# A change to a kernel

A Trainium2 kernel in Tile for eight cores. Each change is traced through the code before it is run; then its result is given, and at the end why.

## The inputs

From the reference program:

~~~python
D_MODEL = 1024
BATCH = 1
SEQ = 512
DEPTH = 2
GRID_W = 64
GLA_HEADS = 4
GLA_DK = 64
GLA_DV = 128
GLA_RANK = 16
GLA_TAU = 16.0
GLA_CHUNK = 64
NA_HEADS = 8
NA_DH = 64
WIN_H = 8
WIN_W = 16
Q_BLOCK_W = 16
K_BLOCK_W = 32
N_EXPERTS = 32
N_GROUPS = 4
EXPERTS_PER_GROUP = N_EXPERTS // N_GROUPS
TOP_K = 2
D_EXPERT = 512
MOE_BLOCK = 128
GLA_QK_W = GLA_HEADS * GLA_DK
GLA_V_W = GLA_HEADS * GLA_DV
NA_W = NA_HEADS * NA_DH
MIX_W = GLA_V_W + NA_W
IN_W = 2 * GLA_QK_W + 2 * GLA_V_W + 2 * GLA_RANK + 3 * NA_W
EPS = 1e-6
NEG = -1e30
kernel_name = "hybrid_gla_natten_grouped_moe_encoder"
_drawn_inputs = setup_float32
def setup_float32(seed: int = 0) -> dict:
    key = jax.random.key(0)
    ks = jax.random.split(key, 20)
    nrm = lambda k, s: jax.random.normal(k, s, jnp.float32)
    D = D_MODEL
    return {
        "x": nrm(ks[0], (BATCH, SEQ, D)),
        "c": nrm(ks[1], (BATCH, D)),
        "w_ada": nrm(ks[2], (DEPTH, D, 6 * D)) * (0.5 * D ** -0.5),
        "b_ada": nrm(ks[3], (DEPTH, 6 * D)) * 0.02,
        "attn_norm": 1.0 + 0.05 * nrm(ks[4], (DEPTH, D)),
        "ffn_norm": 1.0 + 0.05 * nrm(ks[5], (DEPTH, D)),
        "w_in": nrm(ks[6], (DEPTH, D, IN_W)) * D ** -0.5,
        "gla_gate_w": nrm(ks[7], (DEPTH, 2, GLA_RANK, GLA_QK_W)) * GLA_RANK ** -0.5,
        "gla_gate_b": 0.1 * nrm(ks[8], (DEPTH, 2, GLA_QK_W)),
        "gla_out_norm": 1.0 + 0.05 * nrm(ks[9], (DEPTH, GLA_DV)),
        "na_q_norm": 1.0 + 0.05 * nrm(ks[10], (DEPTH, NA_DH)),
        "na_k_norm": 1.0 + 0.05 * nrm(ks[11], (DEPTH, NA_DH)),
        "na_rpb": 0.02 * nrm(ks[12], (DEPTH, NA_HEADS, 2 * WIN_H - 1, 2 * WIN_W - 1)),
        "w_out": nrm(ks[13], (DEPTH, MIX_W, D)) * MIX_W ** -0.5,
        "router_w": nrm(ks[14], (D, N_EXPERTS)) * D ** -0.5,
        "router_b": 0.01 * nrm(ks[15], (N_EXPERTS,)),
        "w1": nrm(ks[16], (DEPTH, N_EXPERTS, D, D_EXPERT)) * D ** -0.5,
        "w3": nrm(ks[17], (DEPTH, N_EXPERTS, D, D_EXPERT)) * D ** -0.5,
        "w2": nrm(ks[18], (DEPTH, N_EXPERTS, D_EXPERT, D)) * D_EXPERT ** -0.5,
    }
def setup_float32(seed=0):
    import zlib
    import numpy as np
    out = dict(_drawn_inputs(seed))
    spreads = {}
    factors = {'na_q_norm': 8.0, 'na_k_norm': 4.388, 'na_rpb': 8.0}
    for name, (base, spread) in spreads.items():
        noise = np.random.default_rng([zlib.crc32(name.encode()), seed]).standard_normal(out[name].shape)
        drawn = base * np.exp(spread * noise) if base else spread * noise
        out[name] = __import__('jax').numpy.asarray(drawn.astype(out[name].dtype))
    for name, factor in factors.items():
        out[name] = (out[name] * factor).astype(out[name].dtype)
    return out
def setup_inputs():
    return {k: jnp.asarray(v).astype(jnp.bfloat16) for k, v in setup_float32(0).items()}
~~~

## The kernel

This version passes the check below. Parts that the changes do not touch are left out, as marked.

~~~python
import numpy as np
import ml_dtypes
import concourse.bass as bass
from concourse import mybir
F32 = mybir.dt.float32
BF = mybir.dt.bfloat16
U16 = mybir.dt.uint16
FP = mybir.dt.float16
ACTF = mybir.ActivationFunctionType
ALU = mybir.AluOpType
AX = mybir.AxisListType
RG = [list(range(8))]
C = 64
I32 = mybir.dt.int32
EPS = 1e-6
NEG = -1e30
BLK = [0, 8, 24, 32]
def input_shard_spec():
    eight = ("core_a", "core_b", "hbm")
    return {
        "gla_gate_w": (None, None, None, ("core_a", "core_b")),
        "gla_gate_b": (None, None, ("core_a", "core_b")),
        "na_rpb": (None, eight, None, None),
        "w1": (None, eight, None, None),
        "w3": (None, eight, None, None),
        "w2": (None, eight, None, None),
    }
# ... lines 28 to 39 left out
    same = (a // 64) == (b // 64)
# ... lines 41 to 65 left out
DUMP = None
def kernel(tc, ins, outs):
# ... lines 68 to 72 left out
    with st:
        EN = mybir.EngineType
        st.enter_context(tc.manual_schedule(engines={EN.PE, EN.Activation, EN.DVE, EN.SP, EN.Pool}))
# ... lines 76 to 78 left out
        sb = st.enter_context(tc.sbuf_pool(name="sb", bufs=1))
        ps = st.enter_context(tc.psum_pool(name="ps", bufs=7))
        pw = st.enter_context(tc.psum_pool(name="pw", bufs=1))
        def T(shape, dt=F32, tag=None, bufs=None, name=None):
            return sb.tile(list(shape), dt, tag=tag or name, name=name or tag, bufs=bufs)
        def PS(name="b", dt=F32):
            return ps.tile([128, 512 if dt == F32 else 1024], dt, tag="b", name=name)
        def dump(nm, ap):
            if DUMP is not None and nm in DUMP:
                dd = nc.dram_tensor("d_" + nm, list(ap.shape), ap.dtype)
                sp.dma_start(out=dd[tuple(slice(None) for _ in ap.shape)], in_=ap)
        def mm(out, lhsT, rhs, start, stop, **kw):
            return pe.matmul(out, lhsT, rhs, start=start, stop=stop, skip_group_check=True, **kw)
        wmz = T([128, 512], BF, name="wmz")
        dve.memset(wmz[:], 0.0)
        wps = pw.tile([128, 512], F32, name="wps")
        def warm(n):
            for _ in range(n):
                mm(wps[:], wmz[:, 0:128], wmz[:], True, True)
# ... lines 98 to 102 left out
        def CC(k):
            return cst[:, coff[k][0]:coff[k][1]]
        ident, ones = CC("ident"), CC("ones")
        def gate(dma, on):
            tc.add_manual_dep(dma.ins, on.ins.name, mybir.DependencyInfo(mybir.DependencyClass.Sync, mybir.DependencyReason.DATA), reason="load order")
        pend = []
        def ld(out, in_):
            d = sp.dma_start(out=out, in_=in_)
            while pend:
                gate(d, pend.pop())
            return d
        def after(inst):
            pend[:] = [inst]
        zt = T([16, 64], BF, name="zt")
        pool.memset(zt[:], 0.0)
        rpb = [nc.dram_tensor(f"rpbpad{l}", [16, 64], BF) for l in range(2)]
# ... lines 119 to 121 left out
        def load_wada(l, part):
            n, off = ((256, 0), (512, 2048))[part]
            w = T([128, 8, n], BF, tag=f"wada{part}")
            src = ins["w_ada"][l].rearrange("(p k) c -> p k c", p=128)
            for h in range(2 + 2 * part):
                q = 4 - 2 * part
                ld(w[:, q * h:q * h + q], src[:, q * h:q * h + q, bass.ds(pid * n + off, n)])
            return w
# ... lines 130 to 142 left out
        def load_win_b(l, w):
            src = ins["w_in"][l].rearrange("(k p) c -> p k c", p=128)
            hg = (pid // 2) * 64
            w["fm"] = T([128, 8, 4, 128], BF, tag="wfm")
            ld(w["fm"][:, :, 2, 0:64], src[:, :, bass.ds(pid * 64 + 1568, 64)])
            ld(w["fm"][:, :, 2, 64:128], src[:, :, bass.ds(pid * 64 + 2080, 64)])
            ld(w["fm"][:, :, 3, 0:64], src[:, :, bass.ds(pid * 64 + 1024, 64)])
            ld(w["fm"][:, :, 3, 64:128], src[:, :, bass.ds(pid * 64 + 2592, 64)])
            ld(w["zv"][:, :, 128:192], src[:, :, bass.ds(pid * 64 + 512, 64)])
            ld(w["zv"][:, :, 192:256], src[:, :, bass.ds(hg + 256, 64)])
            ld(w["fm"][:, :, 0, 0:64], src[:, :, bass.ds(hg, 64)])
        def dup_win(w):
            for h in range(2):
                pool.tensor_copy(w["fm"][:, :, 1, 64 * h:64 * h + 64], w["zv"][:, :, 192:256])
            pool.tensor_copy(w["fm"][:, :, 0, 64:128], w["fm"][:, :, 0, 0:64])
        def load_wout(l):
            big = T([128, 4, 4, 1024], BF, tag="w2b", name="wout")
            w = big[:, 0:2].rearrange("p a k c -> p (a k) c")
            for h in range(2):
                src = ins["w_out"][l, h * 512:(h + 1) * 512].rearrange("(s p) c -> p s c", p=64)
                for g in range(4):
                    ld(w[h * 64:h * 64 + 64, 2 * g:2 * g + 2], src[:, 2 * g:2 * g + 2])
            return w
        def load_mats(l, ws, *which):
            for e, i in which:
                nm = ("w1", "w3", "w2")[i]
                n = (8, 8, 4)[i]
                if nm not in ws:
                    ws[nm] = T([128, 4, n, 4096 // n], BF, tag=nm + "b", name=nm)
                src = ins[nm][l, e].rearrange("(k p) c -> p k c", p=128)
                for h in range(4):
                    q = n // 4
                    ld(ws[nm][:, e, q * h:q * h + q], src[:, q * h:q * h + q])
# ... lines 176 to 192 left out
        def bcast(out, in_, **kw):
            with tc.collective(replica_groups=RG, shared_outs=[out], sems=1) as cc:
                (r,) = cc.sems
                inc = cc.remote_dma_broadcast_einops(out, in_, remote_sem=r, **kw)
                cc.wait_inc(r, inc, acquire=[out])
# ... lines 198 to 204 left out
        for t in range(4):
            junk = T([128, 1024], BF, tag="f2", bufs=8, name="junk")
            if t % 2 == 0:
                act.activation(junk[:], xtok[:, t], ACTF.Square, accum_out=ss4[:, t:t + 1])
            else:
                dve.scalar_tensor_tensor(junk[:], xtok[:, t], 1.0, xtok[:, t], ALU.mult, ALU.mult, accum_out=ss4[:, t:t + 1])
        ce = T([128, 8], F32, name="ce")
        act.activation(ce[:], cT[:], ACTF.Exp, scale=-1.0)
        dve.tensor_scalar(ce[:], ce[:], 1.0, None, ALU.add)
        dve.reciprocal(ce[:], ce[:])
        cact = T([128, 8], FP, name="cact")
        dve.tensor_tensor(cact[:], ce[:], cT[:], ALU.mult)
        rs4 = T([128, 4], F32, name="rs4")
        rsqrt(nc, act, rs4[:], ss4[:], 1.0 / 1024, EPS)
        xn = T([128, 4, 1024], FP, tag="g8", bufs=4, name="xn")
        for t in range(4):
            dve.tensor_scalar(xn[:, t], xtok[:, t], rs4[:, t:t + 1], None, ALU.mult)
# ... lines 222 to 224 left out
        def hp_group(k2):
            hp = PS("hp", FP)
            for k in (2 * k2, 2 * k2 + 1):
                for t in range(4):
                    o = (k % 2) * 512 + t * 128
                    pe.transpose(hp[:, o:o + 128], xn[:, t, k * 128:(k + 1) * 128], idh[:])
                hps.append(hp[:, (k % 2) * 512:(k % 2) * 512 + 512])
        def mod_send(m):
            bcast(m[1][:], m[0][:], repeat="R p j -> S p R j")
        def mod_mv(l, w, part, go=True):
# ... lines 235 to 240 left out
            i_ = dve.tensor_copy(ms[:], mp[:, 0:n])
            mod = T([128, 8, n], F32, tag=f"mod{part}", bufs=2)
            if not go:
                return (ms, mod), i_
            mod_send((ms, mod))
            return mod, i_
        def mod_post(l, part, mod):
            n = (2, 4)[part]
            mv = mod[:].rearrange("p r j -> p (r j)")
            o = 48 * l + 16 * part
            dve.tensor_tensor(mv, mv, bcol[:, o:o + 8 * n], ALU.add)
            return mv
        def mod_a(l, mod):
            mv = mod_post(l, 0, mod)
            s1 = T([128, 8], F32, tag="s1", bufs=2)
            dve.scalar_tensor_tensor(s1[:], mv[:, 8:16], 1.0, vcol[:, 8 * l:8 * l + 8], ALU.add, ALU.mult)
            return dict(sh1=mv[:, 0:8], s1=s1)
        def mod_b(l, mod, d):
            mv = mod_post(l, 1, mod)
            d.update(g1=mv[:, 0:8], sh2=mv[:, 8:16], sc2=mv[:, 16:24], g2=mv[:, 24:32])
        def mod_c(l, d):
            s2 = T([128, 8], F32, tag="s2", bufs=2)
            dve.scalar_tensor_tensor(s2[:], d["sc2"], 1.0, vcol[:, 16 + 8 * l:24 + 8 * l], ALU.add, ALU.mult)
            wr = T([128, 8, 32], F32, tag="wr", bufs=2)
            pool.tensor_tensor(wr[:], rw32[:], s2[:].unsqueeze(2).to_broadcast([128, 8, 32]), ALU.mult)
            cp = PS("cp")
            for k in range(8):
                mm(cp[0:64, 0:32], d["sh2"][:, k:k + 1].to_broadcast([128, 64]), rw32[:, k, :], k == 0, k == 7)
            cvec = T([64, 32], F32, tag="cvec", bufs=2)
            dve.tensor_copy(cvec[:], cp[0:64, 0:32])
            d["s2"], d["wr"], d["cvec"] = s2, wr, cvec
        def prep_wz(w, l_, mid=lambda: None):
# ... lines 273 to 275 left out
            mid()
            lt = T([32, 8, 128], BF, tag="f2", bufs=8, name="lt")
            act.copy(lt[:], tp[0:32, :].rearrange("p (k c) -> p k c", k=8))
            for h in range(2):
# ... lines 280 to 282 left out
                if h == 0 or l_ == 1:
                    act.copy(w["zv"][:, 4 * h:4 * h + 4, 0:128], zp[:].rearrange("p (k c) -> p k c", k=4))
                else:
                    dve.tensor_copy(w["zv"][:, 4:8, 0:128], zp[:].rearrange("p (k c) -> p k c", k=4))
        mda, ia = mod_mv(0, wada0, 0)
# ... lines 288 to 302 left out
        for l in range(2):
            ld(rpb[l][0:15, 16:47], ins["na_rpb"][l, 0])
        xo_tok = T([64, 1024], BF, tag="f2", bufs=8, name="xo_tok")
        nam = T([128, 768], BF, tag="f2", bufs=8, name="nam")
        ld(nam[:], namd[:, :])
        ld(xo_tok[:], ins["x"][0, bass.ds(pid * 64, 64), :])
# ... lines 309 to 313 left out
        for l in range(2):
            bt = T([128, 8, 64], BF, tag="h1", bufs=10, name="biasT")
            for b in range(2):
                base = rpb[l][0:1, 8 * b:8 * b + 1]
                src = bass.AP(base.tensor, base.offset, [[64, 8], [1, 8], [1, 512]])
                ld(bt[64 * b:64 * b + 64].rearrange("p a c -> p (a c)"), src)
            biasT.append(bt)
        wadab0 = load_wada(0, 1)
        wout0 = load_wout(0)
        moe0 = {}
        load_mats(0, moe0, (0, 0), (0, 1), (1, 0), (1, 1))
        hT = T([128, 8, 512], FP, tag="g8", bufs=4, name="hT")
        for k in range(8):
            if k in (0, 1, 7):
                act.activation(hT[:, k, :], hps[k], ACTF.Identity, bias=mod0["sh1"][:, k:k + 1], scale=mod0["s1"][:, k:k + 1])
            else:
                dve.tensor_scalar(hT[:, k, :], hps[k], mod0["s1"][:, k:k + 1], mod0["sh1"][:, k:k + 1], ALU.mult, ALU.add)
        dup_win(win0)
        rw32 = T([128, 8, 32], F32, name="rw32")
        rbb = T([64, 32], F32, name="rbb")
        xT0 = T([128, 8, 64], F32, tag="xT", bufs=2)
        for l in range(2):
            b2 = T([128, 3, 256], BF, name=f"biasM{l}")
            for ty in range(3):
                pool.tensor_tensor(b2[:, ty].rearrange("p (b k c) -> p k b c", b=4, k=8),
                                   biasT[l][:, :, [16, 8, 0][ty]:[16, 8, 0][ty] + 32].rearrange("p k (b c) -> p k b c", b=4),
                                   nam[:].rearrange("p (a k b c) -> p a k b c", a=3, k=8, b=4)[:, ty], ALU.add)
            biasT[l] = b2
        pool.tensor_copy(rw32[:], rwb[:])
        md = {}
        def gap0():
            warm(3)
            mod_b(0, md["b0"], mod0)
            xp = PS("xp", BF)
            for k in range(8):
                pe.transpose(xp[:, k * 64:(k + 1) * 64], xo_tok[:, k * 128:(k + 1) * 128], ident[0:64, 0:64])
            act.copy(xT0[:], xp[:, 0:512].rearrange("p (k t) -> p k t", k=8))
            rbp = PS("rbp")
            mm(rbp[0:64, 0:32], ones[0:1, 0:64], rbrow[:], True, True)
            dve.tensor_copy(rbb[:], rbp[0:64, 0:32])
            mod_c(0, mod0)
            warm(1)
        def mid0():
            md["b0"], _ = mod_mv(0, wadab0, 1)
        def gap1():
            warm(3)
            mod_b(1, md["b1"][1], mod1)
            mod_c(1, mod1)
            warm(4)
        def mixer(l, hT, w, bt, gap, hook, mid, hook2):
            def fm(i):
                o = PS("fm")
                for k in ((0, 2, 1, 3, 4, 5, 7, 6) if l == 0 and i == 2 else range(8)):
                    rhs = hT[:, k, :]
                    if i >= 2:
                        rhs = rhs.rearrange("p (r b c) -> p b r c", r=8, b=8)
                    mm(o[:], w["fm"][:, k, i, :], rhs, k == 0, k == (6 if l == 0 and i == 2 else 7))
                return o
            nap = fm(2)
# ... lines 373 to 375 left out
            for t in range(4):
                o = zv[t // 2][:, (t % 2) * 256:(t % 2) * 256 + 256]
                for k in range(8):
                    mm(o, hT[:, k, t * 128:(t + 1) * 128], w["zv"][:, k, :], k == 0, False)
                mm(o[:, 0:128], ones[0:1, 0:128], w["gb"][:], False, True)
            msp = PS("msp")
            mm(msp[:], CC("bd64"), sq[:], True, True)
            za = T([128, 512], F32, tag="f2", bufs=8, name="za")
            zh = [z[:].rearrange("p (t c) -> p t c", t=2)[:, :, 0:128] for z in zv]
            vh = [z[:].rearrange("p (t c) -> p t c", t=2)[:, :, 128:256].rearrange("p t (a c) -> p t a c", a=2) for z in zv]
            la = T([128, 4, 128], BF, tag="h1", bufs=10, name="la")
            for h in range(2):
                act.activation(za[:, 256 * h:256 * h + 256].rearrange("p (t c) -> p t c", t=2), zh[h], ACTF.Abs)
            act.activation(za[:], za[:], ACTF.Exp, scale=-1.0)
            act.activation(za[:], za[:], ACTF.Ln, bias=1.0)
            for h in range(2):
                dve.scalar_tensor_tensor(la[:, 2 * h:2 * h + 2], zh[h], 0.0,
                                         za[:, 256 * h:256 * h + 256].rearrange("p (t c) -> p t c", t=2), ALU.min, ALU.subtract)
            rsn = T([128, 512], F32, tag="f2", bufs=8, name="rsn")
            rsqrt(nc, act, rsn[:], msp[:], 1.0, EPS)
            qp = fm(0)
# ... lines 397 to 417 left out
            for h in range(2):
                act.copy(vk[:, 2 * h:2 * h + 2], vh[h])
            ea = T([128, 512], F32, tag="f2", bufs=8, name="ea")
            eb = T([128, 512], F32, tag="f2", bufs=8, name="eb")
            act.activation(ea[:], bfm[:], ACTF.Exp)
            act.activation(eb[:], bfm[:], ACTF.Exp, scale=-1.0)
            kh = T([128, 4, 2, 64], BF, tag="h1", bufs=10, name="kh")
            dve.tensor_tensor(kh[:], ek[:], vk[:, :, 1:2, :].to_broadcast([128, 4, 2, 64]), ALU.mult)
            nmax = T([128, 4], F32, tag="nmax")
            nsum = T([128, 4], F32, tag="nsum")
            P = T([128, 4, 256], FP, tag="f2", bufs=8, name="Pna")
            nas = []
            for h in range(2):
                sp_ = PS("nas")
                nas.append(sp_)
                for j in range(2):
                    n = 2 * h + j
                    mm(sp_[:, j * 256:(j + 1) * 256], CC("anti"), bt[:, [0, 1, 1, 2][n]], j == 0, False)
                for j in range(2):
                    n = 2 * h + j
                    mm(sp_[:, j * 256:(j + 1) * 256], qT[:, n * 128:(n + 1) * 128], kT[:, BLK[n] * 8:BLK[n] * 8 + 256], False, True)
            up = PS("up")
            upv = up[:, 0:256].rearrange("p (s c) -> p s c", s=4)
# ... lines 441 to 451 left out
            U = T([128, 3, 64], F32, tag="U")
# ... lines 453 to 457 left out
            for n in range(4):
                dve.tensor_scalar(P[:, n], P[:, n], nsum[:, n:n + 1], None, ALU.mult)
            dve.scalar_tensor_tensor(U[:, 1], U[:, 0], sce[:, 1, 0:1], U[:, 1], ALU.mult, ALU.add)
            dve.scalar_tensor_tensor(U[:, 2], U[:, 1], sce[:, 2, 0:1], U[:, 2], ALU.mult, ALU.add)
            for s_ in range(1, 4):
                dve.tensor_scalar(Sc[0:64, s_, :], U[0:64, s_ - 1, :], sce[0:64, s_, 1:2], None, ALU.mult)
# ... lines 464 to 478 left out
            act.copy(vT[64:128, :], ggp[64:128, :])
            ge = T([64, 512], F32, tag="f2", bufs=8, name="ge")
            act.activation(ge[:], ggp[0:64, :], ACTF.Exp, scale=-1.0)
            act.activation(ge[:], ge[:], ACTF.Ln, bias=1.0)
            act.activation(ge[:], ge[:], ACTF.Exp, scale=-1.0)
            vnp = PS("vnp", FP)
            for i in range(7):
                pe.transpose(vnp[:, i * 64:(i + 1) * 64], vT[64:128, i * 64:i * 64 + 128], idh[64:128, 64:128])
            PT = T([128, 8, 128], FP, tag="f2", bufs=8, name="PTna")
# ... lines 488 to 493 left out
            for c in range(4):
                cs = slice(c * 128, (c + 1) * 128)
                mm(og[0:64, cs], vk[:, c, 0, :], sT[:, c, :], True, False)
                mm(og[0:64, cs], Sc[:, c, :], qd[:, cs], False, True)
            for n in range(4):
                for h in range(2):
# ... lines 500 to 506 left out
            hook2(i_s)
            recv = T([128, 8, 128], BF, tag="f2", bufs=8, name="recv")
            bcast(recv[:], send[:], rearrange="R p S f -> S p R f")
            gap()
            return recv
        def attn_out(l, recv, xT, mod, wout):
            rv = recv[0:64].rearrange("p (h a) f -> p h a f", a=2)
            sqr = T([64, 4, 2, 64], BF, tag="h1", bufs=10, name="sqr")
# ... lines 515 to 528 left out
            for g, h in ((0, 0), (0, 1), (1, 0), (1, 1)):
# ... lines 530 to 532 left out
                if g == 1:
                    for m in range(4):
                        k = 4 * h + m
                        dve.scalar_tensor_tensor(x1[:, k], ops[h][:, m * 64:(m + 1) * 64], mod["g1"][:, k:k + 1], xT[:, k], ALU.mult, ALU.add)
                    hs = slice(4 * h, 4 * h + 4)
                    act.activation(sq[:, hs], x1[:, hs], ACTF.Square)
            return x1, sq
        def ssum(sq, tok):
# ... lines 541 to 546 left out
            r = T([128, 65], F32, tag="rsd")
            n = 65 if tok else 64
            if tok:
                act.activation(r[:, 0:64], p[:, 0:64], ACTF.Ln, scale=1.0 / 1024, bias=EPS)
                act.activation(r[0:64, 64:65], p[0:64, 64:65], ACTF.Ln, scale=1.0 / 1024, bias=EPS)
                act.activation(r[0:64, 64:65], r[0:64, 64:65], ACTF.Exp, scale=-0.5)
                act.activation(r[:, 0:64], r[:, 0:64], ACTF.Exp, scale=-0.5)
            else:
                rsqrt(nc, act, r[:, 0:64], p[:, 0:64], 1.0 / 1024, EPS)
            return r
        def moe(l, x1, sq1, mod, ws, last, hook, mida, midb, mide, late, lasth):
# ... lines 558 to 560 left out
            for h in range(2):
                for k in range(4 * h, 4 * h + 4):
                    mm(lp[0:64, 0:32], x1[:, k, :], mod["wr"][:, k, :], k == 0, k == 7)
                for k in range(4 * h, 4 * h + 4):
                    mm(p2[0:64, 0:1], sq1[:, k, :], ones[:, 0:1], k == 0, k == 7)
                for k in range(4 * h, 4 * h + 4):
                    mm(p[:, 0:64], ones, sq1[:, k, :], k == 0, k == 7)
            r = T([128, 65], F32, tag="rsd")
            act.activation(r[0:64, 64:65], p2[0:64, 0:1], ACTF.Ln, scale=1.0 / 1024, bias=EPS)
            act.activation(r[0:64, 64:65], r[0:64, 64:65], ACTF.Exp, scale=-0.5)
            act.activation(r[:, 0:64], p[:, 0:64], ACTF.Ln, scale=1.0 / 1024, bias=EPS)
            act.activation(r[:, 0:64], r[:, 0:64], ACTF.Exp, scale=-0.5)
            t = T([128, 8, 64], F32, tag="f2", bufs=8, name="wot")
            bc = lambda ap, a, b: ap[:, a:b].unsqueeze(2).to_broadcast([128, b - a, 64])
            rb = lambda a, b: r[:, 0:64].unsqueeze(1).to_broadcast([128, b - a, 64])
            pool.tensor_tensor(t[:, 5:8], x1[:, 5:8], bc(mod["s2"], 5, 8), ALU.mult)
            lg = T([64, 32], F32, tag="lg")
            dve.scalar_tensor_tensor(lg[:], lp[0:64, 0:32], r[0:64, 64:65], mod["cvec"][:], ALU.mult, ALU.add)
            act.activation(lg[:], lg[:], ACTF.Exp, scale=-1.0)
            h2 = T([128, 8, 64], FP, tag="h1", bufs=10, name="h2own")
            dve.tensor_tensor(t[:, 0:5], x1[:, 0:5], rb(0, 5), ALU.mult)
            for k in (3, 4):
                act.activation(h2[:, k], t[:, k], ACTF.Identity, bias=mod["sh2"][:, k:k + 1], scale=mod["s2"][:, k:k + 1])
            dve.tensor_tensor(t[:, 0:3], t[:, 0:3], bc(mod["s2"], 0, 3), ALU.mult)
            dve.tensor_tensor(h2[:, 0:3], t[:, 0:3], bc(mod["sh2"], 0, 3), ALU.add)
            pool.tensor_tensor(t[:, 5:8], t[:, 5:8], rb(5, 8), ALU.mult)
            pool.tensor_tensor(h2[:, 5:8], t[:, 5:8], bc(mod["sh2"], 5, 8), ALU.add)
            g4 = lambda ap: ap.rearrange("p (g e) -> p g e", g=4)
            dve.tensor_scalar(lg[:], lg[:], 1.0, None, ALU.add)
            dve.reciprocal(lg[:], lg[:])
            sel = T([64, 4, 8], F32, tag="sel")
            dve.tensor_tensor(sel[:], g4(lg[:]), g4(rbb[:]), ALU.add)
            m8 = T([64, 4, 8], F32, tag="m8")
            for g in range(4):
                dve.max(m8[:, g], sel[:, g])
            gs = T([64, 4], F32, tag="gs")
            gm = T([64, 1], F32, tag="gm")
            dve.tensor_tensor(gs[:], m8[:, :, 0], m8[:, :, 1], ALU.add)
            dve.tensor_reduce(gm[:], gs[:], AX.X, ALU.max)
            dve.tensor_scalar(gs[:], gs[:], gm[:], 1e30, ALU.is_lt, ALU.mult)
            dve.tensor_tensor(gs[:], gs[:], m8[:, :, 1], ALU.add)
            mk = T([64, 4, 8], F32, tag="mk")
            dve.tensor_tensor(mk[:], sel[:], gs[:].unsqueeze(2).to_broadcast([64, 4, 8]), ALU.is_ge)
# ... lines 604 to 606 left out
            G = T([128, 32], BF, tag="G")
# ... lines 608 to 616 left out
            act.copy(ht[:], tp[:, 0:512])
            h2a = T([128, 8, 512], FP, tag="g8", bufs=4, name="h2all")
            with tc.collective(replica_groups=RG, shared_outs=[Gr[:], h2a[:]], sems=3) as cc:
                ra, rb, rc = cc.sems
                ib = cc.remote_dma_broadcast_einops(h2a[:, :, 0:256], ht[:, 0:256], remote_sem=rb, repeat="R p f -> S p R f")
# ... lines 622 to 630 left out
            rk = PS("rk")
            mm(rk[:, 0:32], CC("btri"), msk[:], True, False)
            for d in range(1, 8):
                mm(rk[:, 4 * d:32], CC("bones"), msk[:, 0:32 - 4 * d], False, d == 7)
            for R in range(8):
                mm(rk[:, 64:68], CC("bones"), msk[:, 4 * R:4 * R + 4], False, R == 7)
            r1 = T([128, 32, 2], FP, tag="r1")
            dve.scalar_tensor_tensor(r1[:], rk[:, 0:32].unsqueeze(2).to_broadcast([128, 32, 2]), 1.0,
                                     msk[:].unsqueeze(2).to_broadcast([128, 32, 2]), ALU.add, ALU.mult)
            P = T([128, 8, 4, C], BF, tag="g8", bufs=4, name="P")
            iov = CC("iota").rearrange("p (c b) -> p c b", b=2).unsqueeze(1)
            def onehot(q):
                pq = P[:, 2 * q:2 * q + 2].rearrange("p r e (c b) -> p (r e) c b", b=2)
                dve.tensor_tensor(pq, iov[:, :, 0:C // 2].to_broadcast([128, 8, C // 2, 2]),
                                  r1[:, 8 * q:8 * q + 8, :].unsqueeze(2).to_broadcast([128, 8, C // 2, 2]), ALU.is_equal)
# ... lines 646 to 649 left out
            hix = T([128, 2], F32, tag="hix")
            hii = T([128, 2], I32, tag="hii")
            ovr = T([128, 4], F32, tag="ovr")
            r4 = T([128, 8, 2], BF, tag="r4")
# ... lines 654 to 656 left out
            hbc = hot[:].unsqueeze(1)
            dve.scalar_tensor_tensor(cnt[:], CC("i04"), 0.125, rk[:, 64:68], ALU.mult, ALU.add)
            onehot(1)
            dve.tensor_reduce(cmx[:], cnt[:], AX.X, ALU.max)
# ... lines 661 to 663 left out
            dve.tensor_tensor(r4e[:], r1[:].rearrange("p (r e) b -> p r b e", e=4), hbc.unsqueeze(1).to_broadcast([128, 8, 2, 4]), ALU.mult)
            dve.tensor_reduce(r4[:], r4e[:], AX.X, ALU.add)
            P4 = T([128, 8, C], BF, tag="h1", bufs=10, name="P4")
            dve.tensor_tensor(P4[:].rearrange("p r (c b) -> p r c b", b=2), iov[:, :, C // 2:C].to_broadcast([128, 8, C // 2, 2]),
                              r4[:].unsqueeze(2).to_broadcast([128, 8, C // 2, 2]), ALU.is_equal)
            dve.scalar_tensor_tensor(r4e[:, 0, 0, :], hot[:], 1.0, CC("i04"), ALU.mult, ALU.mult, accum_out=hix[:, 0:1])
            dve.scalar_tensor_tensor(ovr[:], hot[:], -float(C), cnt[:], ALU.mult, ALU.add)
            dve.tensor_reduce(hix[:, 1:2], ovr[:], AX.X, ALU.max)
            dve.tensor_copy(hii[:], hix[:])
            midb()
            PG = T([64, 32, C], BF, tag="g8", bufs=4, name="PG")
            PG4 = T([64, 8, C], BF, tag="h1", bufs=10, name="PG4")
            pool.tensor_tensor(PG[:], P[0:64].rearrange("p r e c -> p (r e) c"),
                               Gr[0:64].rearrange("p r e -> p (r e)").unsqueeze(2).to_broadcast([64, 32, C]), ALU.mult)
            pool.tensor_tensor(g4e[:], Gr[0:64], hot[0:64].unsqueeze(1).to_broadcast([64, 8, 4]), ALU.mult)
            PT = T([128, 3, 512], BF, tag="PT")
            def ptrans():
                for ti in range(2):
                    tp = PS("ptt", BF)
                    for R in range(8):
                        pe.transpose(tp[:, R * 64:R * 64 + 64], PG[:, 4 * R + 2 * ti:4 * R + 2 * ti + 2, :].rearrange("p e c -> p (e c)"), ident[0:64, 0:64])
                    (dve.tensor_copy, act.copy)[ti](PT[:, ti], tp[:, 0:512])
            def ptrans4():
                tp = PS("ptt", BF)
                for R in range(8):
                    pe.transpose(tp[0:64, R * 64:R * 64 + 64], PG4[:, R, :], ident[0:64, 0:64])
                act.copy(PT[0:64, 2], tp[0:64, 0:512])
            XT = T([128, 8, 4 * C], FP, tag="g8", bufs=4, name="XT")
            for g in range(2):
                A, B = PS("gA"), PS("gB")
                for i in range(2):
                    j = 2 * g + i
                    for R in range(8):
                        mm(A[:, 256 * i:256 * i + 256], h2a[0:64, R, j * 128:(j + 1) * 128], P[0:64, R].rearrange("p e c -> p (e c)"), R == 0, R == 7)
                        mm(B[:, 256 * i:256 * i + 256], h2a[64:128, R, j * 128:(j + 1) * 128], P[64:128, R].rearrange("p e c -> p (e c)"), R == 0, R == 7)
                act.copy(XT[:, 2 * g:2 * g + 2], A[:].rearrange("p (i c) -> p i c", i=2))
                dve.tensor_copy(XT[:, 2 * g + 4:2 * g + 6], B[:].rearrange("p (i c) -> p i c", i=2))
            dve.tensor_reduce(g4[:], g4e[:], AX.X, ALU.add)
            pool.tensor_tensor(PG4[:], P4[0:64], g4[:].unsqueeze(2).to_broadcast([64, 8, C]), ALU.mult)
            XT4 = T([128, 8, C], FP, tag="h1", bufs=10, name="XT4")
            A, B = PS("gA"), PS("gB")
            for j in range(4):
                for R in range(8):
                    mm(A[:, C * j:C * j + C], h2a[0:64, R, j * 128:(j + 1) * 128], P4[0:64, R], R == 0, R == 7)
                    mm(B[:, C * j:C * j + C], h2a[64:128, R, j * 128:(j + 1) * 128], P4[64:128, R], R == 0, R == 7)
            act.copy(XT4[:, 0:4], A[:, 0:4 * C].rearrange("p (i c) -> p i c", i=4))
            dve.tensor_copy(XT4[:, 4:8], B[:, 0:4 * C].rearrange("p (i c) -> p i c", i=4))
            def silu(h1, h3, n, p, sg=None, hm=None):
                if sg is None:
                    sg = T([128, 512], F32, tag="f2", bufs=8, name="sg")
                    hm = T([128, 512], BF, tag="h1", bufs=10, name="hm")
                sv = sg[0:p, 0:n]
                act.activation(sv, h1, ACTF.Exp, scale=-1.0)
                act.activation(sv, sv, ACTF.Ln, bias=1.0)
                act.activation(sv, sv, ACTF.Exp, scale=-1.0)
                dve.tensor_tensor(sv, sv, h1, ALU.mult)
                dve.tensor_tensor(hm[0:p, 0:n], sv, h3, ALU.mult)
                return hm
            def extra_passes(OV, w1, w3, w2):
                b1, b2 = PS("xa"), PS("xb")
                tp = PS("xt", FP)
                tq = PS("xq", BF)
                Px = T([128, 8, C], BF, tag="h1", bufs=10, name="Px")
                PGx = T([64, 8, C], BF, tag="h1", bufs=10, name="PGx")
                Xx = T([128, 8, C], FP, tag="h1", bufs=10, name="Xx")
                PTx = T([64, 512], BF, tag="h1", bufs=10, name="PTx")
                hm = T([128, 512], BF, tag="h1", bufs=10, name="hmx")
                hTx = T([128, 4, C], BF, tag="h1", bufs=10, name="hTx")
                X = T([64, 1024], FP, tag="f2", bufs=8, name="X")
                yx = T([64, 1024], BF, tag="f2", bufs=8, name="yx")
                sg = T([128, 512], F32, tag="f2", bufs=8, name="sgx")
                rkf = T([128, 32], F32, tag="rkf")
                rkx = T([128, 32], F32, tag="rkx")
                lim = T([128, 4], F32, tag="lim")
                lmx = T([128, 1], F32, tag="lmx")
                lmi = T([128, 1], I32, tag="lmi")
                re = lambda t: t[:].rearrange("p (r e) -> p r e", e=4)
                dve.tensor_copy(rkf[:], r1[:, :, 0])
                dve.tensor_scalar(rkx[:], rkf[:], C + 0.5, None, ALU.is_gt)
                dve.tensor_tensor(re(rkx), re(rkx), hot[:].unsqueeze(1).to_broadcast([128, 8, 4]), ALU.mult)
                dve.scalar_tensor_tensor(rkx[:], rkf[:], 2 * C + 0.5, rkx[:], ALU.is_lt, ALU.mult)
                dve.tensor_scalar(rkx[:], rkx[:], -1.0, 1.0, ALU.mult, ALU.add)
                dve.tensor_tensor(rkf[:], rkf[:], rkx[:], ALU.mult)
                dve.tensor_scalar(lim[:], ovr[:], C + 0.5, None, ALU.is_gt)
                dve.tensor_tensor(lim[:], lim[:], cnt[:], ALU.mult)
                dve.tensor_reduce(lmx[:], lim[:], AX.X, ALU.max)
                dve.tensor_copy(lmi[:], lmx[:])
                dve.memset(OV[:], 0.0)
                top = nc.values_load(lmi[0:1, 0:1], min_val=0, max_val=512)
                with tc.For_i(C, top, C):
                    dve.tensor_scalar(rkf[:], rkf[:], -float(C), None, ALU.add)
                    with tc.For_i(0, 4, 1) as e:
                        one = lambda ap: ap.rearrange("p a c -> p (a c)")
                        dve.tensor_tensor(Px[:], CC("iota")[:, 0:C].unsqueeze(1).to_broadcast([128, 8, C]),
                                          re(rkf)[:, :, bass.ds(e, 1)].to_broadcast([128, 8, C]), ALU.is_equal)
                        dve.tensor_tensor(PGx[:], Px[0:64], Gr[0:64, :, bass.ds(e, 1)].to_broadcast([64, 8, C]), ALU.mult)
                        for h, b in ((0, b1), (1, b2)):
                            for R in range(8):
                                mm(b[0:64, :], Px[64 * h:64 * h + 64, R, :], h2a[64 * h:64 * h + 64, R, :], R == 0, R == 7)
                            act.copy(X[:, 512 * h:512 * h + 512], b[0:64, :])
                        for k in range(8):
                            pe.transpose(tp[:, C * k:C * k + C], X[:, 128 * k:128 * k + 128], idh[0:64, 0:64])
                        act.copy(Xx[:], tp[:, 0:8 * C].rearrange("p (k c) -> p k c", k=8))
                        for R in range(8):
                            pe.transpose(tq[0:64, R * 64:R * 64 + 64], PGx[:, R, :], ident[0:64, 0:64])
                        act.copy(PTx[:], tq[0:64, 0:512])
                        for w, b in ((w1, b1), (w3, b2)):
                            for k in range(8):
                                mm(b[0:64, :], Xx[:, k, :], one(w[:, bass.ds(e, 1), k, :]), k == 0, k == 7)
                        silu(b1[0:64, :], b2[0:64, :], 512, 64, sg, hm)
                        for m in range(4):
                            pe.transpose(tq[:, C * m:C * m + C], hm[0:64, m * 128:(m + 1) * 128], ident[0:64, 0:64])
                        act.copy(hTx[:], tq[:, 0:4 * C].rearrange("p (m c) -> p m c", m=4))
                        for nh, b in ((0, b1), (1, b2)):
                            for m in range(4):
                                mm(b[0:64, :], hTx[:, m, :], one(w2[:, bass.ds(e, 1), m, nh * 512:(nh + 1) * 512]), m == 0, m == 3)
                            act.copy(yx[:, nh * 512:(nh + 1) * 512], b[0:64, :])
                        for k in range(8):
                            b = (b1, b2)[k % 2]
                            mm(b[:], yx[:, k * 128:(k + 1) * 128], PTx[:], True, True)
                            dve.scalar_tensor_tensor(OV[:, k, :], b[:], mod["g2"][:, k:k + 1], OV[:, k, :], ALU.mult, ALU.add)
            hms = [None] * 4
            w1, w3, w2 = ws["w1"], ws["w3"], ws["w2"]
            hv = nc.values_load(hii[0:1, 0:1], engines=(mybir.EngineType.PE,), min_val=0, max_val=3)
            OV = T([128, 8, 512], BF, tag="g8", bufs=4, name="OV")
            nov = nc.values_load(hii[0:1, 1:2], min_val=0, max_val=512)
            with tc.If(nov > C, preferred_fallthrough_block=False):
                extra_passes(OV, w1, w3, w2)
            y = T([128, 2, 1024], BF, tag="g8", bufs=4, name="y")
            y4 = T([64, 1024], BF, tag="f2", bufs=8, name="y4")
            def g1(e):
                h1, h3 = PS("h1"), PS("h3")
                for w, h in ((w1, h1), (w3, h3)):
                    for m in range(4):
                        for k in range(8):
                            mm(h[:, m * C:(m + 1) * C], w[:, e, k, m * 128:(m + 1) * 128], XT[:, k, e * C:(e + 1) * C], k == 0, k == 7)
                hms[e] = silu(h1[:, 0:4 * C], h3[:, 0:4 * C], 4 * C, 128)
            def g1x():
                h1, h3 = PS("h1"), PS("h3")
                for w, h in ((w1, h1), (w3, h3)):
                    for k in range(8):
                        mm(h[0:64, :], XT4[:, k, :], w[:, bass.ds(hv, 1), k, :].rearrange("p a c -> p (a c)"), k == 0, k == 7)
                return silu(h1[0:64, :], h3[0:64, :], 512, 64)
            def trx(hm4):
                tp = PS("hmt", BF)
                for m in range(4):
                    pe.transpose(tp[:, C * m:C * m + C], hm4[0:64, m * 128:(m + 1) * 128], ident[0:64, 0:64])
                hT4 = T([128, 4, C], BF, tag="h1", bufs=10, name="hT4")
                dve.tensor_copy(hT4[:], tp[:, 0:4 * C].rearrange("p (m c) -> p m c", m=4))
                return hT4
            def g2(p):
                for nh in range(2):
                    yp = PS("yp")
                    for m in range(4):
                        for i in range(2):
                            mm(yp[64 * i:64 * i + 64, :], hms[2 * p + i][:, m * C:(m + 1) * C], w2[:, 2 * p + i, m, nh * 512:(nh + 1) * 512], m == 0, m == 3)
                    (act.copy if nh == 0 else dve.tensor_copy)(y[:, p, nh * 512:(nh + 1) * 512], yp[:])
            def g2x(hT4):
                for nh in range(2):
                    yp = PS("yp")
                    for m in range(4):
                        mm(yp[0:64, :], hT4[:, m, :], w2[:, bass.ds(hv, 1), m, nh * 512:(nh + 1) * 512].rearrange("p a c -> p (a c)"), m == 0, m == 3)
                    (act.copy if nh == 0 else dve.tensor_copy)(y4[:, nh * 512:(nh + 1) * 512], yp[0:64, :])
            for e in range(4):
                g1(e)
            hm4 = g1x()
            ptrans()
            ptrans4()
            mide()
            g2(0)
            hT4 = trx(hm4)
            g2(1)
            g2x(hT4)
            cbs = {}
            def comb(k, es):
                if k not in cbs:
                    cbs[k] = PS("cb")
                for e in es:
                    if e < 2:
                        mm(cbs[k][:], y[:, e, k * 128:(k + 1) * 128], PT[:, e, :], e == 0, False)
                    else:
                        mm(cbs[k][:], y4[:, k * 128:(k + 1) * 128], PT[0:64, 2, :], False, True)
            late()
            for k in range(4):
                comb(k, range(2))
            x2 = T([128, 8, 64], BF if last else F32, tag="h1" if last else "xT", bufs=10 if last else 2, name="x2")
            sq2 = None if last else T([128, 8, 64], BF, tag="h1", bufs=10, name="sqo")
            Ys = T([128, 4096], BF, tag="g8", bufs=4, name="Ys")
            YR = T([128, 4096], BF, tag="g8", bufs=4, name="YR")
            nv = nc.values_load(hii[0:1, 1:2], engines=(mybir.EngineType.DVE,), min_val=0, max_val=512)
            PCS = ((0, 4), (4, 6), (6, 8))
            for a, b in PCS:
                reg = Ys[:, a * 512:b * 512].rearrange("p (s k t) -> p s k t", s=8, t=64)
                for k in range(a, b):
                    if k >= 4:
                        comb(k, range(2))
                for k in range(a, b):
                    comb(k, [2])
                for k in range(a, b):
                    src = cbs[k][:].rearrange("p (s t) -> p s t", s=8)
                    sc = mod["g2"][:, k:k + 1]
                    if k % 2 == 0:
                        act.activation(reg[:, :, k - a, :], src, ACTF.Copy, scale=sc)
                    else:
                        dve.tensor_scalar(reg[:, :, k - a, :], src, sc, None, ALU.mult)
                with tc.If(nv > C, preferred_fallthrough_block=False):
                    dve.tensor_tensor(reg, reg, OV[:, a:b, :].rearrange("p k (s t) -> p s k t", s=8), ALU.add)
                bcast(YR[:, a * 512:b * 512].rearrange("p (r f) -> p r f", r=8), Ys[:, a * 512:b * 512].rearrange("p (s f) -> p s f", s=8),
                      rearrange="R p S f -> S p R f")
            lasth()
            for a, b in PCS:
                hs = slice(a, b)
                yp = PS("ysum")
                n = (b - a) * 64
                for R in range(8):
                    mm(yp[:, 0:n], ident, YR[:, a * 512 + R * n:a * 512 + R * n + n], R == 0, R == 7)
                dve.tensor_tensor(x2[:, hs], yp[:, 0:n].rearrange("p (m t) -> p m t", t=64), x1[:, hs], ALU.add)
                if not last:
                    act.activation(sq2[:, hs], x2[:, hs], ACTF.Square)
                else:
                    tp = PS("xop", BF)
                    for k in range(b - a):
                        pe.transpose(tp[0:64, k * 128:(k + 1) * 128], x2[:, a + k, :], ident)
                    xo = T([64, 512], BF, tag="h1", bufs=10, name="xo")
                    act.copy(xo[:, 0:2 * n], tp[0:64, 0:2 * n])
                    fin = T([64, 8, 512], BF, tag="g8", bufs=4, name="fin")
                    fv = fin[:].rearrange("p r f -> p (r f)")[:, 0:16 * n].rearrange("p (r f) -> p r f", r=8)
                    bcast(fv, xo[:, 0:2 * n], repeat="R p f -> S p R f")
                    sp.dma_start(out=outs[0][0].rearrange("(r t) f -> t r f", r=8)[:, :, a * 128:b * 128], in_=fv)
            return x2, sq2
        win1 = {}
        st1 = {}
        def hk0(i_):
            pass
        def hk1(i_):
            after(i_)
            win1.update(load_win_a(1))
            load_mats(0, moe0, (2, 0), (2, 1), (3, 0))
            st1["wada"] = load_wada(1, 0)
        def hk2(i_):
            after(i_)
            load_mats(0, moe0, (3, 1), (0, 2), (1, 2), (2, 2), (3, 2))
            st1["wadab"] = load_wada(1, 1)
            load_win_b(1, win1)
        def mida0():
            def f():
                md["a1"], _ = mod_mv(1, st1["wada"], 0, False)
            prep_wz(win1, 1, f)
        def midb0():
            warm(2)
        def mide0():
            mod_send(md["a1"])
        def late1():
            mod1.update(mod_a(1, md["a1"][1]))
            md["b1"], _ = mod_mv(1, st1["wadab"], 1, False)
        def lasth0():
            mod_send(md["b1"])
# ... lines 921 to 923 left out
        dump("x1", x1[:])
        x2, sq2 = moe(0, x1, sq1, mod0, moe0, False, hk2, mida0, midb0, mide0, late1, lasth0)
        dump("x2", x2[:])
        u1 = T([128, 8, 64], F32, tag="f2", bufs=8, name="u1")
        for h in range(2):
            hs = slice(4 * h, 4 * h + 4)
            (pool, dve)[h].tensor_tensor(u1[:, hs], x2[:, hs], mod1["s1"][:, hs].unsqueeze(2).to_broadcast([128, 4, 64]), ALU.mult)
        r = ssum(sq2, False)
        ho = T([128, 8, 64], FP, tag="h1", bufs=10, name="h2own")
        bck = lambda ap, a, b: ap[:, a:b].unsqueeze(2).to_broadcast([128, b - a, 64])
        bcr = lambda a, b: r[:, 0:64].unsqueeze(1).to_broadcast([128, b - a, 64])
        for eng, a, b in ((dve, 0, 5), (pool, 5, 8)):
            eng.tensor_tensor(u1[:, a:b], u1[:, a:b], bcr(a, b), ALU.mult)
            eng.tensor_tensor(ho[:, a:b], u1[:, a:b], bck(mod1["sh1"], a, b), ALU.add)
        warm(14)
        hT1 = T([128, 8, 512], FP, tag="g8", bufs=4, name="hT")
        hv = hT1[:].rearrange("p k (r t) -> p k r t", r=8)
        with tc.collective(replica_groups=RG, shared_outs=[hT1[:]], sems=2) as cc:
            ra, rb = cc.sems
            ia = cc.remote_dma_broadcast_einops(hv[:, 0:4], ho[:, 0:4], remote_sem=ra, repeat="R p k t -> S p k R t")
# ... lines 944 to 948 left out
        def hk3(i_):
            after(i_)
            st1["wout"] = load_wout(1)
            load_mats(1, moe1, (0, 0), (0, 1), (1, 0), (1, 1))
        def hk4(i_):
            after(i_)
            load_mats(1, moe1, (2, 0), (2, 1), (3, 0))
        def hk5(i_):
            after(i_)
            load_mats(1, moe1, (3, 1), (0, 2), (1, 2), (2, 2), (3, 2))
# ... lines 959 to 961 left out
        moe(1, x3, sq3, mod1, moe1, True, hk5, lambda: warm(10), lambda: warm(2), lambda: None, lambda: None, lambda: None)
def rsqrt(nc, act, out, in_, scale, eps):
    act.activation(out, in_, ACTF.Ln, scale=scale, bias=eps)
    act.activation(out, out, ACTF.Exp, scale=-0.5)
~~~

## The check

Each version is built for the chip and then run in the instruction-level simulator with its race detector on. The run must end, and the outputs must be finite and agree with the reference within bounds. A version can fail by a data race, a semaphore race, a deadlock, NaN or inf, wrong values, a read of memory that it has not written, or a refusal by the build. The simulator fills memory that was never written with NaN and refuses most reads of bytes that still belong to an earlier tile. Tile gives a tile its slot at its first write; tiles of one tag take their slots in the order in which the code first writes them, while other ready work may be reordered; a deadlock over slots is found when the kernel is built. The race detector takes semaphore waits and drains, with what follows from them, as order. Queue order serves between TensorE's matmuls and transposes, except in the row-tile case below; on another engine it does not order a compute instruction's write after an earlier compute instruction's read, whatever the distance. It also counts as data races, when nothing orders them, two engines on one PSUM bank and 32-partition quadrant, reads included; two matmuls from different row tiles of one tiling mode into one bank and quadrant; and two Pool instructions in which different Q7 cores both read or both write the same 16 partitions, the cores being counted from each operand's start partition. A wait on an engine's compute instruction covers its earlier compute instructions. Most reads of SBUF or PSUM bytes last written under another tensor's name are refused, padding included.

## Change 1, to the kernel above

~~~diff
--- before.py
+++ after.py
@@ -748,7 +748,6 @@
                 dve.tensor_tensor(lim[:], lim[:], cnt[:], ALU.mult)
                 dve.tensor_reduce(lmx[:], lim[:], AX.X, ALU.max)
                 dve.tensor_copy(lmi[:], lmx[:])
-                dve.memset(OV[:], 0.0)
                 top = nc.values_load(lmi[0:1, 0:1], min_val=0, max_val=512)
                 with tc.For_i(C, top, C):
                     dve.tensor_scalar(rkf[:], rkf[:], -float(C), None, ALU.add)
@@ -785,12 +784,6 @@
             hms = [None] * 4
             w1, w3, w2 = ws["w1"], ws["w3"], ws["w2"]
             hv = nc.values_load(hii[0:1, 0:1], engines=(mybir.EngineType.PE,), min_val=0, max_val=3)
-            OV = T([128, 8, 512], BF, tag="g8", bufs=4, name="OV")
-            nov = nc.values_load(hii[0:1, 1:2], min_val=0, max_val=512)
-            with tc.If(nov > C, preferred_fallthrough_block=False):
-                extra_passes(OV, w1, w3, w2)
-            y = T([128, 2, 1024], BF, tag="g8", bufs=4, name="y")
-            y4 = T([64, 1024], BF, tag="f2", bufs=8, name="y4")
             def g1(e):
                 h1, h3 = PS("h1"), PS("h3")
                 for w, h in ((w1, h1), (w3, h3)):
@@ -827,6 +820,13 @@
             for e in range(4):
                 g1(e)
             hm4 = g1x()
+            OV = T([128, 8, 512], BF, tag="g8", bufs=4, name="OV")
+            pool.memset(OV[:], 0.0)
+            nov = nc.values_load(hii[0:1, 1:2], min_val=0, max_val=512)
+            with tc.If(nov > C, preferred_fallthrough_block=False):
+                extra_passes(OV, w1, w3, w2)
+            y = T([128, 2, 1024], BF, tag="g8", bufs=4, name="y")
+            y4 = T([64, 1024], BF, tag="f2", bufs=8, name="y4")
             ptrans()
             ptrans4()
             mide()
@@ -844,30 +844,19 @@
                     else:
                         mm(cbs[k][:], y4[:, k * 128:(k + 1) * 128], PT[0:64, 2, :], False, True)
             late()
-            for k in range(4):
-                comb(k, range(2))
+            comb(0, range(2))
+            comb(1, range(2))
             x2 = T([128, 8, 64], BF if last else F32, tag="h1" if last else "xT", bufs=10 if last else 2, name="x2")
             sq2 = None if last else T([128, 8, 64], BF, tag="h1", bufs=10, name="sqo")
             Ys = T([128, 4096], BF, tag="g8", bufs=4, name="Ys")
             YR = T([128, 4096], BF, tag="g8", bufs=4, name="YR")
-            nv = nc.values_load(hii[0:1, 1:2], engines=(mybir.EngineType.DVE,), min_val=0, max_val=512)
             PCS = ((0, 4), (4, 6), (6, 8))
             for a, b in PCS:
                 reg = Ys[:, a * 512:b * 512].rearrange("p (s k t) -> p s k t", s=8, t=64)
                 for k in range(a, b):
-                    if k >= 4:
-                        comb(k, range(2))
-                for k in range(a, b):
-                    comb(k, [2])
-                for k in range(a, b):
-                    src = cbs[k][:].rearrange("p (s t) -> p s t", s=8)
-                    sc = mod["g2"][:, k:k + 1]
-                    if k % 2 == 0:
-                        act.activation(reg[:, :, k - a, :], src, ACTF.Copy, scale=sc)
-                    else:
-                        dve.tensor_scalar(reg[:, :, k - a, :], src, sc, None, ALU.mult)
-                with tc.If(nv > C, preferred_fallthrough_block=False):
-                    dve.tensor_tensor(reg, reg, OV[:, a:b, :].rearrange("p k (s t) -> p s k t", s=8), ALU.add)
+                    comb(k, [2] if k < 2 else range(3))
+                    dve.scalar_tensor_tensor(reg[:, :, k - a, :], cbs[k][:].rearrange("p (s t) -> p s t", s=8), mod["g2"][:, k:k + 1],
+                                             OV[:, k, :].rearrange("p (s t) -> p s t", s=8), ALU.mult, ALU.add)
                 bcast(YR[:, a * 512:b * 512].rearrange("p (r f) -> p r f", r=8), Ys[:, a * 512:b * 512].rearrange("p (s f) -> p s f", s=8),
                       rearrange="R p S f -> S p R f")
             lasth()
~~~

### Trace

1. The hunks, in order.
 - Hunk 1 removes `dve.memset(OV[:], 0.0)` from `extra_passes` (tag g8).
 - Hunk 2 removes the OV tile, the `nov` load, the `If` with `extra_passes`, and the `y` and `y4` tiles from before `g1`.
 - Hunk 3 puts them after `hm4 = g1x()`, with a new unconditional `pool.memset(OV[:], 0.0)`. It touches tags g8, f2, h1 and the PSUM tag b.
 - Hunk 4 precomputes `comb` for k = 0 and 1 only. It drops `nv`, the ACT/DVE scaling pair and the conditional add, and adds one `dve.scalar_tensor_tensor` per k that reads `cbs[k]`, g2 and OV and writes Ys.

2. Are OV's bytes written before every read? The Pool memset names `OV[:]`, which is [128, 8, 512], all partitions and columns. The loop in `extra_passes` reads and rewrites `OV[:, k, :]` on DVE after it, and the last loop reads `OV[:, k, :]` for k = 0..7. Writer and readers use one tile name, so the dependency tracking puts a wait between Pool and DVE. With the branch not taken OV holds zeros and the fused form gives psum*g2 + 0. The values hold either way.

3. Is the fused operand set legal? in0 is a PSUM bank, in1 is SBUF bf16, the scalar is a [128, 1] F32 column and the output is SBUF bf16. The Trainium skill's PSUM page allows at most one PSUM tensor input for a VectorE instruction, and there is one here. Everything starts in quadrant 0. The Pool memset touches SBUF only and starts at partition 0, as the neighbouring Pool writes `PG` and `PG4` do, so its core mapping matches theirs.

4. PSUM at the combine: k = 0 and 1 hold two banks. k = 0 runs `comb(0,[2])`, then DVE reads. k = 2 runs `range(3)`: start True at e = 0, False at e = 1, and False with stop at e = 2. The last trip, k = 7, is the same. Each k has its own bank and all eight contributions are present. K is 128 for e < 2 and 64 for e = 2, both starting at row 0, so these are different tiling modes rather than two row tiles of one mode, and TensorE queue order serves. The live banks stay under 7, since each DVE read frees one.

5. g8, 4 slots. First writes run h2all, P, PG, XT, OV, y, Ys, YR. At the OV memset h2a is live (read in `extra_passes`) and PG is live (read in `ptrans`). P ended with the gathers and PG, and XT ended with g1(3). At least one slot is free. `y` comes in g2 after h2a and PG end. At the end OV, y, Ys and YR make 4. In the last layer `fin` comes after OV and y end. It fits.

6. PSUM at the moved branch: `extra_passes` takes xa, xb, xt and xq, 4 banks. Every h1/h3 pair of g1 and g1x was read by `silu` before it. 4 of 7 fit.

7. f2, 8 slots: the `sg` tiles of the five `silu` calls are dead once `hm` is written, and the branch adds X, yx and sgx. `y4` is first written in g2x. No excess appears.

8. h1, 10 slots. The tiles live when the branch begins are counted now. `silu` without arguments executes `hm = T([128, 512], BF, tag="h1", bufs=10, name="hm")`. g1(0)..g1(3) leave four, all kept in `hms[e]` and read by `g2(0)` and `g2(1)`, which stand after the branch. `g1x` leaves `hm4`, read by `trx(hm4)` after `g2(0)`. `PG4` is read by `ptrans4()`, also after the branch. `XT4` ended in g1x, and `P4` ended with the gathers and PG4. That makes 6 slots held whose last readers all lie later in the manual order.

9. What does the branch ask of h1? `Px`, `PGx`, `Xx`, `PTx`, `hmx` and `hTx`: six tiles declared outside the two `For_i` loops and written inside them. 6 + 6 = 12 against 10. At the old place the held tiles were PG4 and XT4, and 2 + 6 = 8 fitted; the hms did not exist yet.

10. Could the six share slots inside the body? By last use within one trip, Px ends before Xx is written and PGx before PTx. At most about three would be live, and 6 + 3 = 9 would fit. That needs a release inside the loop body of a tile declared outside the loop. A release depends on all accessors, and such a tile may be carried to the next trip, as `rkf`, declared beside them, is. A release after the loop is therefore the safe reading. The code also hoists `sg` and `hm` out of the loop through `silu(..., sg, hm)`, which fits tiles held for the whole loop. The printed lines do not settle this fully.

11. Under the held reading: Px takes the 7th slot, PGx the 8th, Xx the 9th, PTx the 10th. `hmx` is first written by DVE in `silu(b1..., sg, hm)` and needs an 11th. The candidates are hms[0..3], hm4 and PG4, released only by TensorE work queued behind the branch under `manual_schedule`. The branch is one discrete unit, so that work cannot pass it. The slot wait has no possible supplier. This arises at build, whether or not the branch would be taken at run time.

12. Remaining places. `hii` is not rewritten between its load and the later `nov` load. `hv` serves g1x before and g2x after the branch on the PE register, as it lived across the branch before. `Gr`, `r1`, `hot`, `cnt` and `ovr` are read in the branch and not overwritten by g1. `bcast` of Ys now depends on DVE writes only, and those are tracked. No race comes from these.

13. Weighing: values, operands, g8, f2 and PSUM close. The one open count is h1, 12 tiles against 10 slots, with six holders read only after the branch. If tiles declared outside a loop are held to its end, the build meets a slot deadlock first; if they are released inside the body, the version passes. The forecast is the slot deadlock, with real doubt left by step 10.

Verdict before the run: it deadlocks (chance of passing: 36 in 100).

### Result

The version deadlocked.

~~~text
concourse.bass_interp.DeadlockException: Deadlock detected!
Tile Px_1511 (needed by I-1506, BassTileConditionalBlock from kernel.py::826) is waiting for a slot of tag 'h1' of pool 'sb' (bufs=10); only 6 of that tag's slots are held (by PG4_1015, hm_1240, hm_1313, hm_1386, hm_1459, hm_1484), but this control-flow block can't start until as many are free as its body uses.
If the tiles on a line above must be live at the same time, raise bufs= for their tag or give some of them another tag.
Core 0, ins I-1667, InstMatmult from kernel.py::684 deadlocked waiting for instruction I-1506, BassTileConditionalBlock from kernel.py::826 to start in instruction I-1667
Core 0, ins I-1667, InstMatmult from kernel.py::684 deadlocked waiting for instruction I-1603, InstMatmult from kernel.py::767 to start in instruction I-1667
Core 0, ins I-1668, InstMatmult from kernel.py::684 deadlocked waiting for instruction I-1603, InstMatmult from kernel.py::767 to start in instruction I-1668
Core 0, ins I-1668, InstMatmult from kernel.py::684 deadlocked waiting for instruction I-1667, InstMatmult from kernel.py::684 to start in instruction I-1668
Core 0, ins I-1669, InstMatmult from kernel.py::684 deadlocked waiting for instruction I-1668, InstMatmult from kernel.py::684 to start in instruction I-1669
Core 0, ins I-1670, InstMatmult from kernel.py::684 deadlocked waiting for instruction I-1668, InstMatmult from /op
~~~

## Trying a fix

Steps 8, 9 and 11 found this fault: `PG4` and five `hm` tiles hold 6 of the 10 h1 slots, and the block at 826 needs 6 before it starts. Two fewer h1 tiles inside supply the 4 that are free. f2, with larger slots and three block tiles, can take `hmx` and `hTx`.

~~~diff
--- before.py
+++ after.py
@@ -728,6 +728,6 @@
                 Xx = T([128, 8, C], FP, tag="h1", bufs=10, name="Xx")
                 PTx = T([64, 512], BF, tag="h1", bufs=10, name="PTx")
-                hm = T([128, 512], BF, tag="h1", bufs=10, name="hmx")
-                hTx = T([128, 4, C], BF, tag="h1", bufs=10, name="hTx")
+                hm = T([128, 512], BF, tag="f2", bufs=8, name="hmx")
+                hTx = T([128, 4, C], BF, tag="f2", bufs=8, name="hTx")
                 X = T([64, 1024], FP, tag="f2", bufs=8, name="X")
                 yx = T([64, 1024], BF, tag="f2", bufs=8, name="yx")
~~~

h1 then counts 6 held and 4 asked, exactly 10. f2 counts `X`, `yx`, `sgx`, `hmx` and `hTx`, five of 8, and the printed `sg` tiles end before the branch; at most three tiles of left-out lines may stay live there. The slots of f2 already carry 2048 bytes per partition, so no space is added. The remaining doubt is a fault in g8 or in the fused combine that the deadlock hid. Chance of passing: 85 in 100.

The patched version passed the check.

The pass confirms that h1 suffices with four block tiles and that f2 can take five. The patch cures the shortage and keeps the whole move. It gives up f2 room: the block now needs five free slots there at once. The output does not show that the branch was entered, and the patched version was not run on a chip. The forecast guessed at the f2 tiles of left-out lines; the pass shows only that they leave enough room. h1 has no slot to spare here.

## Why change 1 failed

The message's rule decides the case: a control-flow block "can't start until as many are free as its body uses". The whole demand on h1 had to be free at once, beside every tile whose last reader stands behind the block. In the kernel before the change the branch stood ahead of `g1`. By the code `PG4` and `XT4` were then the h1 tiles held, so 2 + 6 = 8 fitted.

On a chip. The build stops while the instructions are being ordered, so no program exists and nothing reaches a chip.

The trace in hindsight. The forecast was right, and steps 8 and 9 decided it. Step 11 has the mechanism wrong in one place: "Px takes the 7th slot" and "`hmx` ... needs an 11th". Here the block took no slot at all. It needed its whole demand on h1 free before it started, and the tile reported as waiting is `Px`, with only 6 slots held. Step 10 left open whether tiles are released inside the loop body. The message rules out a start on partial space. The block was refused with 4 slots free, so its demand is not the "about three" of step 10, with which 6 + 3 = 9 would have fitted. The message does not say whether tiles could be released during a trip. Its holder list confirms step 8. Step 7 saw no excess on f2, and the patched version, which puts two more tiles there, bears that out.

To carry over. When a conditional block is moved past code that leaves tiles live, count per tag the tiles held across the block plus all those first written in its body, since the message shows that the block here could not start until its whole demand on h1 was free. Check whether the holders' last readers stand behind the block.
